# A change to a kernel

A Trainium2 kernel in Tile. Each change is traced through the code before it is run; then its result is given, and at the end why.

## The inputs

From the reference program:

~~~python
D_MODEL = 1024
BATCH = 1
SEQ = 1024
DEPTH = 2
HEAD_DIM = 64
N_GROUPS = 4
GROUP_WIDTH = D_MODEL // N_GROUPS
N_GROUP_HEADS = GROUP_WIDTH // HEAD_DIM
N_IN_SLICES = 13
D_IN = N_IN_SLICES * GROUP_WIDTH
D_FF = 4 * D_MODEL
CONV_WIDTH = 4
RG_LRU_C = 8.0
RET_CHUNK = 128
HGRN_CHUNK = 64
SB_BLOCK = 128
ROPE_BASE = 10000.0
LN_EPS = 1e-5
NORM_EPS = 1e-6
GATE_FLOOR = 1e-30
DEEPNORM_ALPHA = (2 * DEPTH) ** 0.25
DEEPNORM_BETA = (8 * DEPTH) ** -0.25
kernel_name = "hybrid_rglru_retention_stickbreak_hgrn2"
_drawn_inputs = setup_inputs
def setup_inputs(seed: int = 0) -> dict:
    key = jax.random.key(seed)
    ks = jax.random.split(key, 24)
    f32 = jnp.float32
    nrm = lambda k, shape, s: jax.random.normal(k, shape, f32) * s
    lam_u = jax.random.uniform(ks[10], (DEPTH, GROUP_WIDTH), f32, minval=0.9, maxval=0.999)
    lam_p = lam_u ** (1.0 / RG_LRU_C)
    return {
        "x": jax.random.normal(ks[0], (BATCH, SEQ, D_MODEL), f32),
        "ln_in_g": 1.0 + nrm(ks[1], (D_MODEL,), 0.02),
        "ln_in_b": nrm(ks[2], (D_MODEL,), 0.02),
        "w_in": nrm(ks[3], (DEPTH, D_MODEL, D_IN), D_MODEL ** -0.5),
        "conv_w": nrm(ks[4], (DEPTH, CONV_WIDTH, GROUP_WIDTH), CONV_WIDTH ** -0.5),
        "conv_b": nrm(ks[5], (DEPTH, GROUP_WIDTH), 0.02),
        "rg_wa": nrm(ks[6], (DEPTH, N_GROUP_HEADS, HEAD_DIM, HEAD_DIM), HEAD_DIM ** -0.5),
        "rg_ba": nrm(ks[7], (DEPTH, N_GROUP_HEADS, HEAD_DIM), 0.1),
        "rg_wx": nrm(ks[8], (DEPTH, N_GROUP_HEADS, HEAD_DIM, HEAD_DIM), HEAD_DIM ** -0.5),
        "rg_bx": nrm(ks[9], (DEPTH, N_GROUP_HEADS, HEAD_DIM), 0.1),
        "rg_lambda": jnp.log(lam_p) - jnp.log1p(-lam_p),
        "ret_norm_g": 1.0 + nrm(ks[11], (DEPTH, GROUP_WIDTH), 0.02),
        "hgrn_lb_logits": nrm(ks[12], (DEPTH, GROUP_WIDTH), 0.5),
        "hgrn_norm_g": 1.0 + nrm(ks[13], (DEPTH, GROUP_WIDTH), 0.02),
        "w_out": nrm(ks[14], (DEPTH, D_MODEL, D_MODEL), D_MODEL ** -0.5 * DEEPNORM_BETA),
        "ln1_g": 1.0 + nrm(ks[15], (DEPTH, D_MODEL), 0.02),
        "ln1_b": nrm(ks[16], (DEPTH, D_MODEL), 0.02),
        "w_up": nrm(ks[17], (DEPTH, D_MODEL, D_FF), D_MODEL ** -0.5),
        "w_down": nrm(ks[18], (DEPTH, D_FF, D_MODEL), D_FF ** -0.5 * DEEPNORM_BETA),
        "ln2_g": 1.0 + nrm(ks[19], (DEPTH, D_MODEL), 0.02),
        "ln2_b": nrm(ks[20], (DEPTH, D_MODEL), 0.02),
    }
def setup_inputs(seed=0):
    import zlib
    import numpy as np
    out = dict(_drawn_inputs(seed))
    spreads = {}
    factors = {'conv_b': 3.026, 'rg_ba': 8.0, 'rg_bx': 8.0, 'ret_norm_g': 8.0, 'hgrn_norm_g': 8.0}
    for name, (base, spread) in spreads.items():
        noise = np.random.default_rng([zlib.crc32(name.encode()), seed]).standard_normal(out[name].shape)
        drawn = base * np.exp(spread * noise) if base else spread * noise
        out[name] = __import__('jax').numpy.asarray(drawn.astype(out[name].dtype))
    for name, factor in factors.items():
        out[name] = (out[name] * factor).astype(out[name].dtype)
    return out
~~~

## The kernel

This version passes the check below. Parts that the changes do not touch are left out, as marked.

~~~python
from contextlib import ExitStack, nullcontext
import numpy as np
import concourse.bass as bass
import concourse.tile as tile
from concourse import mybir
from concourse._compat import with_exitstack
F32 = mybir.dt.float32
F32R = mybir.dt.float32r
BF16 = mybir.dt.bfloat16
U8 = mybir.dt.uint8
I32 = mybir.dt.int32
AF = mybir.ActivationFunctionType
ALU = mybir.AluOpType
AX = mybir.AxisListType
P = 128
S = 1024
DM = 1024
DEPTH = 2
KT = DM // P
NT = S // P
GW = 256
NH = 4
DH = 64
DFF = 4096
LN_EPS = 1e-5
NORM_EPS = 1e-6
GATE_FLOOR = 1e-30
ALPHA = (2 * DEPTH) ** 0.25
LEVELS = (1, 2, 4, 8, 16, 32)
NRAW, NW, NM, NZ = 2, 4, 13, 13
NPG, NPS, NPT, NPO = 3, 2, 2, 1
(A_X, A_G, R_Q, R_K, R_V, R_G, S_Q, S_K, S_V, D_Q, D_F, D_V, D_G) = range(13)
R_CW, R_CB, R_BA, R_BX, R_LAM, R_RG, R_HG, R_LB, N_ROWS = 0, 16, 20, 24, 28, 32, 36, 40, 44
@with_exitstack
def trunk_kernel(ctx, tc, x, ln_in_g, ln_in_b, w_in, conv_w, conv_b, rg_wa, rg_ba, rg_wx, rg_bx, rg_lambda,
# ... lines 36 to 38 left out
    V, A, T = nc.vector, nc.scalar, nc.tensor
    cpool = ctx.enter_context(tc.tile_pool(name="const", bufs=1))
    big = ctx.enter_context(tc.tile_pool(name="big", bufs=1))
    mid = ctx.enter_context(tc.tile_pool(name="mid", bufs=1))
    sm = ctx.enter_context(tc.tile_pool(name="small", bufs=8))
    pg = ctx.enter_context(tc.tile_pool(name="pg", bufs=NPG, space=bass.MemoryType.PSUM))
    pm = ctx.enter_context(tc.tile_pool(name="pm", bufs=1, space=bass.MemoryType.PSUM))
    dpool = ctx.enter_context(tc.tile_pool(name="spill", bufs=1, space=bass.MemoryType.DRAM))
    AHEAD = 3
    FIRST = ((0, 1), (1, 2), (2, 4), (4, 6), (6, 8))
    PROD = lambda s, n: t_m(s, n)
    def t_act(dt, shape, nm):
        return big.tile(shape, dt, tag="act", name=nm, bufs=8)
    def t_raw(nm):
        return big.tile([P, 1024], F32, tag="wraw", name=nm, bufs=NRAW)
    def t_w(nm):
        return big.tile([P, 1024], F32R, tag="w", name=nm, bufs=2 * NW)
    def t_z(shape, nm, dt=F32):
        return big.tile(shape, dt, tag="z", name=nm, bufs=NZ)
    def t_u(dt, shape, nm):
        return big.tile(shape, dt, tag="u", name=nm, bufs=4)
    def t_m(shape, nm):
        return mid.tile(shape, F32, tag="m", name=nm, bufs=NM)
    def t_s(shape, nm):
        return sm.tile(shape, F32, tag="s", name=nm, bufs=10)
    def p_g():
        return pg.tile([P, 512], F32, tag="g", name="pg")
    def p_s():
        return pm.tile([P, 512], F32, tag="s", name="ps", bufs=NPS)
    def p_t():
        return pm.tile([P, 512], F32, tag="t", name="pt", bufs=NPT)
    def p_o():
        return pm.tile([P, 512], F32, tag="o", name="po", bufs=NPO)
    def weave(*gens):
        gens = list(gens)
        while gens:
            gens = [g for g in gens if next(g, g) is not g]
    def boost():
        return tc.high_priority()
    K = {}
    K["eps"] = cpool.tile([P, 1], F32, name="eps")
    V.memset(K["eps"], LN_EPS)
    A.activation(t_s([P, 1], "warm"), K["eps"], AF.Sqrt)
    def bcast_rows(vec):
        t = t_z([P, DM], "lnp")
        nc.sync.dma_start(out=t, in_=vec.rearrange("(o d) -> o d", o=1).to_broadcast([P, DM]))
        return t
    def rsqrt_small(var, scale, eps, n, nm):
        ve = t_s([P, n], nm + "ve")
        V.tensor_scalar(out=ve, in0=var, scalar1=scale, scalar2=eps, op0=ALU.mult, op1=ALU.add)
        r, t = t_s([P, n], nm + "r"), t_s([P, n], nm + "t")
        V.tensor_scalar(out=r.bitcast(I32), in0=ve.bitcast(I32), scalar1=1, scalar2=None, op0=ALU.logical_shift_right)
        V.tensor_scalar(out=r.bitcast(I32), in0=r.bitcast(I32), scalar1=-1.0, scalar2=float(0x5F3759DF),
                        op0=ALU.mult, op1=ALU.add)
        for _ in range(3):
            V.tensor_tensor(out=t, in0=r, in1=r, op=ALU.mult)
            V.scalar_tensor_tensor(out=t, in0=t, scalar=-0.5, in1=ve, op0=ALU.mult, op1=ALU.mult)
            V.scalar_tensor_tensor(out=r, in0=t, scalar=1.5, in1=r, op0=ALU.add, op1=ALU.mult)
        return r
    def ln_stats(zs):
        n = len(zs)
        st, mv = t_s([P, n, 2, 6], "lnst"), t_s([P, n, 2], "lnmv")
        for i, z in enumerate(zs):
            for j in range(2):
                V.bn_stats(out=st[:, i, j, :], in_=z[:, 512 * j:512 * j + 512])
# ... lines 104 to 106 left out
        A.activation(r, var, AF.Sqrt, bias=K["eps"])
        V.tensor_scalar(out=ve, in0=var, scalar1=LN_EPS, scalar2=-0.5, op0=ALU.add, op1=ALU.mult)
        V.reciprocal(out=r, in_=r)
        V.tensor_tensor(out=t, in0=r, in1=r, op=ALU.mult)
        V.tensor_tensor(out=t, in0=t, in1=ve, op=ALU.mult)
        V.scalar_tensor_tensor(out=r, in0=t, scalar=1.5, in1=r, op0=ALU.add, op1=ALU.mult)
        return mv[:, :, 0], r
    def ln_unit(zs):
        mean, r = ln_stats(zs)
        for i, z in enumerate(zs):
            V.tensor_scalar(out=z, in0=z, scalar1=mean[:, i:i + 1], scalar2=r[:, i:i + 1], op0=ALU.subtract,
                            op1=ALU.mult)
    def ln_full(z, gb, bb, dst, last, eng):
        mean, r = ln_stats([z])
        if last:
            for i in range(2):
                c = slice(512 * i, 512 * i + 512)
                V.scalar_tensor_tensor(out=z[:, c], in0=z[:, c], scalar=mean, in1=gb[:, c], op0=ALU.subtract,
                                       op1=ALU.mult)
                V.scalar_tensor_tensor(out=z[:, c], in0=z[:, c], scalar=r, in1=bb[:, c], op0=ALU.mult, op1=ALU.add)
                nc.sync.dma_start(out=dst[:, c], in_=z[:, c])
        else:
            nb = t_s([P, 1], "lnnb")
            V.scalar_tensor_tensor(out=nb, in0=mean, scalar=-1.0, in1=r, op0=ALU.mult, op1=ALU.mult)
            A.activation(z, z, AF.Identity, scale=r, bias=nb)
            eng.tensor_tensor(out=z, in0=z, in1=gb, op=ALU.mult)
            nc.gpsimd.tensor_tensor(out=z, in0=z, in1=bb, op=ALU.add)
            nc.sync.dma_start(out=dst, in_=z)
    class Act:
        def __init__(self, nm):
            self.hi = [[None] * 2 for _ in range(2)]
            self.lo = [[None] * 2 for _ in range(2)]
            self.nm = nm
        def alloc(self, half, g):
            if self.hi[half][g] is None:
                self.hi[half][g] = t_act(F32R, [P, 4, 512], f"{self.nm}h{half}{g}")
                self.lo[half][g] = t_act(F32R, [P, 4, 512], f"{self.nm}l{half}{g}")
            return self.hi[half][g], self.lo[half][g]
        def get(self, which, kt, half):
            return (self.hi if which == 0 else self.lo)[half][kt // 4][:, kt % 4, :]
    def to_act(act, zs, nt, gcol, bcol):
        half, o, n = nt // 4, (nt % 4) * P, len(zs)
        kn = 4 // n
        for g in range(KT // kn):
            pt = p_t().rearrange("p (k c) -> p k c", k=kn)
            h32 = t_m([P, kn, n * P], "h32")
            for j in range(kn):
                k = kn * g + j
                for i in range(n):
                    T.transpose(pt[:, j, i * P:(i + 1) * P], zs[i][:, k * P:(k + 1) * P], ident)
                if n == 1 and j % 2:
                    V.tensor_scalar(out=h32[:, j, :], in0=pt[:, j, :], scalar1=gcol[:, k:k + 1],
                                    scalar2=bcol[:, k:k + 1], op0=ALU.mult, op1=ALU.add)
                else:
                    A.activation(h32[:, j, :], pt[:, j, :], AF.Identity, scale=gcol[:, k:k + 1], bias=bcol[:, k:k + 1])
            k0 = kn * g
            hi, lo = act.alloc(half, k0 // 4)
            hs, ls = [t[:, k0 % 4:k0 % 4 + kn, o:o + n * P] for t in (hi, lo)]
            A.activation(hs, h32, AF.Copy)
            V.tensor_tensor(out=ls, in0=h32, in1=hs.bitcast(F32), op=ALU.subtract)
    def split_w(raw, nm):
        hi, lo = t_w(nm + "h"), t_w(nm + "l")
        with boost():
            A.activation(hi, raw, AF.Copy)
            V.tensor_tensor(out=lo, in0=raw, in1=hi.bitcast(F32), op=ALU.subtract)
        return hi, lo
    def load_cols(w, cols, nm):
        parts = []
        for g in range(2):
            raw = t_raw(nm)
            rv = raw.rearrange("p (k c) -> p k c", k=4)
            o = 0
            for c0, n in cols:
                nc.sync.dma_start(out=rv[:, :, o:o + n],
                                  in_=w[512 * g:512 * g + 512, c0:c0 + n].rearrange("(k p) c -> p k c", p=P))
                o += n
            hi, lo = [t.rearrange("p (k c) -> p k c", k=4) for t in split_w(raw, nm)]
            parts += [(hi[:, k, :], lo[:, k, :]) for k in range(4)]
        return parts
    def load_rows(w, r0, nm):
        raw = t_raw(nm)
        nc.sync.dma_start(out=raw, in_=w[r0:r0 + P, :])
        return split_w(raw, nm)
    def mm3(ps, pairs):
        n = len(pairs)
        for i, ((ah, al), (bh, bl)) in enumerate(pairs):
            T.matmul(ps, ah, bh, start=(i == 0), stop=False)
            T.matmul(ps, ah, bl, start=False, stop=False)
            T.matmul(ps, al, bh, start=False, stop=(i == n - 1))
    def mm3_on(ps, pairs, first):
        n = len(pairs)
        for i, ((ah, al), (bh, bl)) in enumerate(pairs):
            for j, (a, b) in enumerate(((ah, bh), (ah, bl), (al, bh))):
                T.matmul(ps, a, b, start=(first and i == 0 and j == 0), stop=(i == n - 1 and j == 2),
                         skip_group_check=not first)
    def gemm_cm(w, mt, act, half):
        ps = p_g()
        c = slice(mt * P, mt * P + P)
        mm3(ps, [((w[k][0][:, c], w[k][1][:, c]), (act.get(0, k, half), act.get(1, k, half))) for k in range(KT)])
        return ps
    def gemm_tm(ps, w, act, nt):
        half, t = nt // 4, slice((nt % 4) * P, (nt % 4) * P + P)
        mm3(ps, [((act.get(0, k, half)[:, t], act.get(1, k, half)[:, t]), w[k])
                 for k in range(KT)])
    def gemm_tm_pair(w, act, pr):
        ps = p_g().rearrange("p (t c) -> p t c", t=2)
        for i in range(2):
            gemm_tm(ps[:, i, :], w, act, 2 * pr + i)
        return ps
    def rows_to_cols(col, rows):
        n = rows.shape[0]
        pt = p_t()
        T.transpose(pt[:, :n], rows, ident[:n, :n])
        A.activation(col, pt[:, :n], AF.Copy)
    def load_ln_params(nm, g, b, eng):
        g, b = [ap.rearrange("(r p) -> r p", p=P) if len(ap.shape) == 1 else ap.rearrange("l (k p) -> (l k) p", p=P)
                for ap in (g, b)]
        n = g.shape[0]
        rows = t_m([2 * n, P], "lnrow")
        for i, ap in enumerate((g, b)):
            eng.dma_start(out=rows[n * i:n * i + n, :], in_=ap)
        col = cpool.tile([P, 2 * n], F32, name=nm)
        rows_to_cols(col, rows)
        return col[:, :n], col[:, n:]
    def load_params():
        rows = t_m([N_ROWS, P], "prow")
        for r0, ap in ((R_CW, conv_w.rearrange("l w (k p) -> (l w k) p", p=P)),
                       (R_CB, conv_b.rearrange("l (k p) -> (l k) p", p=P)),
                       (R_BA, rg_ba.rearrange("l (k h) j -> (l k) (h j)", h=2)),
                       (R_BX, rg_bx.rearrange("l (k h) j -> (l k) (h j)", h=2)),
                       (R_LAM, rg_lambda.rearrange("l (k p) -> (l k) p", p=P)),
                       (R_RG, ret_norm_g.rearrange("l (k p) -> (l k) p", p=P)),
# ... lines 239 to 241 left out
        col = cpool.tile([P, N_ROWS], F32, name="pcol")
        rows_to_cols(col, rows)
        lam = col[:, R_LAM:R_LAM + 4]
        cf = cpool.tile([P, 2, 4], F32, name="cf")
        e = t_s([P, 4], "e")
        A.activation(e, lam, AF.Abs)
        A.activation(e, e, AF.Exp, scale=-1.0)
        V.tensor_scalar(out=e, in0=e, scalar1=1.0, scalar2=None, op0=ALU.add)
        A.activation(e, e, AF.Ln)
        V.scalar_tensor_tensor(out=e, in0=lam, scalar=0.0, in1=e, op0=ALU.min, op1=ALU.subtract)
        V.tensor_scalar(out=cf[:, 0, :], in0=e, scalar1=8.0, scalar2=0.0, op0=ALU.mult, op1=ALU.min)
        V.tensor_scalar(out=cf[:, 1, :], in0=cf[:, 0, :], scalar1=-1.0, scalar2=None, op0=ALU.mult)
        lg = col[:, R_LB:R_LB + 4].rearrange("p (l k) -> p l k", l=2)
        mx = t_s([P, 2], "mx")
        V.tensor_tensor(out=mx, in0=lg[:, 0, :], in1=lg[:, 1, :], op=ALU.max)
# ... lines 257 to 261 left out
        V.tensor_tensor(out=sme, in0=ex[:, 0, :], in1=ex[:, 1, :], op=ALU.add)
        V.reciprocal(out=sme, in_=sme)
        for l in range(2):
            V.tensor_tensor(out=ex[:, l, :], in0=ex[:, l, :], in1=sme, op=ALU.mult)
        lb = cpool.tile([P, 2, 2, 2], F32, name="lb")
        V.tensor_tensor(out=lb[:, 0, 0, :], in0=ex[:, 0, :], in1=ex[:, 0, :], op=ALU.subtract)
        V.tensor_tensor(out=lb[:, 0, 1, :], in0=ex[:, 0, :], in1=ex[:, 1, :], op=ALU.add)
        V.tensor_tensor(out=lb[:, 0, 1, :], in0=lb[:, 0, 1, :], in1=ex[:, 0, :], op=ALU.subtract)
        V.tensor_scalar(out=lb[:, 1], in0=lb[:, 0], scalar1=-1.0, scalar2=1.0, op0=ALU.mult, op1=ALU.add)
        return col, cf, lb
    def seg(s, kt=None):
        return [(s * GW, GW)] if kt is None else [(s * GW + kt * P, P)]
    def proj_d(l, act, vt, gt):
        def spread(dst, ps, pr, fn):
            pv = ps.rearrange("p t (hp h e) -> p t hp h e", hp=2, h=2)
            c0 = 4 * (pr % 2)
            dv = dst[pr // 2][:, c0:c0 + 4].rearrange("p (t par) hp e -> p t par hp e", par=2)
            for par in range(2):
                for h in range(2):
                    fn(dv[DH * h:DH * h + DH, :, par], pv[DH * par:DH * par + DH, :, :, h, :])
        def silu(d, s_):
            A.activation(d, s_, AF.Sigmoid)
            V.tensor_tensor(out=d, in0=s_, in1=d, op=ALU.mult)
# ... lines 285 to 293 left out
    def mixer_d(l, act, vt, gt):
# ... lines 295 to 312 left out
        def unit(hp, half, q, k, f, state):
# ... lines 314 to 317 left out
            def pairs():
                for c in range(8):
                    for h in range(2):
                        yield c, hr[h], slice(c * DH, (c + 1) * DH)
            def scores():
                ps = p_s().rearrange("p (c t) -> p c t", c=8)
                for c, r, cs in pairs():
                    T.matmul(ps[r, c, :], k[r, cs], q[r, cs], start=True, stop=True)
                return ps
            def sums(prod, n):
                ps = p_s()[:, :n]
                T.matmul(ps, K["ones"], prod[:, :n], start=True, stop=True)
                return ps
# ... lines 331 to 393 left out
            if half == 0:
                V.memset(st[:, 0, :], 0.0)
                s_out = sm.tile([P, DH], F32, tag="dso", name="dso", bufs=2)
# ... lines 397 to 436 left out
    def mixer_c(l, act):
        vt = t_u(F32, [P, 8, 256], "cv")
        def proj_v():
            w = load_cols(w_in[l], seg(S_V), "wc")
            for pr in range(4):
                A.activation(vt[:, 2 * pr:2 * pr + 2, :], gemm_tm_pair(w, act, pr), AF.Copy)
# ... lines 443 to 463 left out
        def block(hp, nb, q, k, po):
            L = (nb + 1) * P
# ... lines 466 to 505 left out
        def pair(hp, q, k):
            for half in range(2):
                po = p_o()
                for nb in range(4 * half, 4 * half + 4):
                    block(hp, nb, q, k, po)
                A.activation(y[:, hp, half * 512:half * 512 + 512], po, AF.Copy)
        q0, k0 = proj_qk(0)
# ... lines 513 to 520 left out
    def proj_b(l, act, which, dst):
        for s in which:
            i = (s - R_Q) % 2
            w = load_cols(w_in[l], seg(s), "wb")
            for pr in range(4):
                ps = gemm_tm_pair(w, act, pr)
                d = dst[pr][:, i]
                if s == R_G:
                    A.activation(d, ps, AF.Sigmoid)
                    V.tensor_tensor(out=d, in0=ps, in1=d, op=ALU.mult)
                else:
                    A.activation(d, ps, AF.Copy)
# ... lines 533 to 545 left out
    def mixer_b(l, qk, vg, y):
        st = sm.tile([P, 2, P], F32, tag="bst", name="bst", bufs=1)
# ... lines 548 to 609 left out
    def proj_a(l, act):
        xs, gs = [], []
        for kt in range(2):
            w = load_cols(w_in[l], seg(A_X, kt) + seg(A_G, kt), "wa")
            xa, g = t_z([P, S], "axa"), t_z([P, S], "ag")
            for half in range(2):
                hs = slice(512 * half, 512 * half + 512)
                A.activation(xa[:, hs], gemm_cm(w, 0, act, half), AF.Copy)
                A.activation(g[:, hs], gemm_cm(w, 1, act, half), AF.Gelu_apprx_tanh)
            xs.append(xa), gs.append(g)
        return xs, gs
    def mixer_a(l, xs, gs, y):
# ... lines 622 to 629 left out
        def pc(row, kt):
            return col[:, row + 2 * l + kt:row + 2 * l + kt + 1]
        def unit(kt, half):
# ... lines 633 to 635 left out
            def cw(w):
                return col[:, R_CW + 8 * l + 2 * w + kt:R_CW + 8 * l + 2 * w + kt + 1]
# ... lines 638 to 662 left out
            if half == 0:
                hs[kt] = sm.tile([P, 1], F32, tag="ahs", name="ahs", bufs=2)
# ... lines 665 to 669 left out
    def cload(nm, ap, dt=F32):
        K[nm] = cpool.tile(list(ap.shape), dt, name=nm)
        if dt == F32:
            nc.scalar.dma_start(out=K[nm], in_=ap)
        else:
            t = t_m(list(ap.shape), "c32")
            nc.scalar.dma_start(out=t, in_=ap)
            V.tensor_copy(K[nm], t)
    spill = dpool.tile([NT, P, DM], F32, name="spill")
    resid = dpool.tile([NT, P, DM], F32, name="resid")
    def residual_rows(g, b):
        r = bcast_rows(g), bcast_rows(b)
        for t in r:
            V.tensor_scalar(out=t, in0=t, scalar1=ALPHA, scalar2=None, op0=ALU.mult)
        return r
    def residual(z, gb, bb):
        V.tensor_tensor(out=z, in0=z, in1=gb, op=ALU.mult)
        V.tensor_tensor(out=z, in0=z, in1=bb, op=ALU.add)
    def residual_spilled(g, b):
        r = t_u(F32, [P, 2, DM], "rgb")
        for i, v in enumerate((g, b)):
            nc.gpsimd.dma_start(out=r[:, i], in_=v.rearrange("(o d) -> o d", o=1).to_broadcast([P, DM]))
        V.tensor_scalar(out=r, in0=r, scalar1=ALPHA, scalar2=None, op0=ALU.mult)
        for nt in range(NT):
            for j in range(2):
                c = slice(512 * j, 512 * j + 512)
                t = t_m([P, 512], "rs")
                nc.gpsimd.dma_start(out=t, in_=spill[nt][:, c])
                residual(t, r[:, 0, c], r[:, 1, c])
                nc.gpsimd.dma_start(out=resid[nt][:, c], in_=t)
    act = Act("x0")
    zs = [t_z([P, DM], "z") for _ in range(NT)]
    def load_x(nt):
        nc.sync.dma_start(out=zs[nt], in_=x[0, nt * P:(nt + 1) * P, :])
    ident = cpool.tile([P, P], F32, name="ident")
# ... lines 705 to 709 left out
    first = proj_d(0, act, vt, gt)
    next(first)
    for nt in range(2, NT):
# ... lines 713 to 722 left out
    ln1 = load_ln_params("lnc1", ln1_g, ln1_b, nc.gpsimd)
    ln2 = load_ln_params("lnc2", ln2_g, ln2_b, nc.gpsimd)
    res_g, res_b = ln_in_g, ln_in_b
    K["col"], K["cf"], K["lb"] = load_params()
    cload("diag", c_diag)
    K["ones"] = cpool.tile([P, P], F32, name="ones")
# ... lines 729 to 736 left out
    K["zero"] = cpool.tile([P, 1], F32, name="zero")
    V.memset(K["zero"], 0.0)
    for l in range(DEPTH):
# ... lines 740 to 745 left out
        ys[2] = mixer_c(l, act)
        qk = [t_z([P, 2, 2, 256], f"bqk{i}") for i in range(4)]
        proj_b(l, act, (R_Q, R_K), qk)
        rotary(qk)
        vg = [t_z([P, 2, 2, 256], f"bvg{i}") for i in range(4)]
        proj_b(l, act, (R_V,), vg)
        xs, gs = proj_a(l, act)
        ys[0] = t_u(F32, [P, 2, S], "ya")
        with boost():
            mixer_a(l, xs, gs, ys[0])
        proj_b(l, act, (R_G,), vg)
        ya = Act("y")
        def split_y(g, t0, n):
            half, o = t0 // 512, t0 % 512
            hi, lo = ya.alloc(half, g // 2)
            ks = slice(2 * (g % 2), 2 * (g % 2) + 2)
            src = ys[g][:, :, t0:t0 + n]
            A.activation(hi[:, ks, o:o + n], src, AF.Copy)
            V.tensor_tensor(out=lo[:, ks, o:o + n], in0=src, in1=hi[:, ks, o:o + n].bitcast(F32), op=ALU.subtract)
        for half in range(2):
            for g in (3, 2, 0):
                split_y(g, 512 * half, 512)
        ys[1] = t_u(F32, [P, 2, S], "yb")
        with boost():
            for pr, _ in enumerate(mixer_b(l, qk, vg, ys[1])):
                split_y(1, 256 * pr, 256)
        if dbg is not None and l == dbg[0]:
            for g in range(4):
                nc.sync.dma_start(out=dbg[1][g], in_=ys[g])
        zs = []
        for nt in range(NT):
            z = t_z([P, DM], "z")
            nc.sync.dma_start(out=z, in_=resid[nt])
            zs.append(z)
        gb, bb = residual_rows(ln1_g[l], ln1_b[l])
        act = Act("m")
        for cqs in ((0, 1), (2,), (3,)):
            ws = [load_cols(w_out[l], [(cq * 256, 256)], "wo") for cq in cqs]
            for nt in range(NT):
                for i, cq in enumerate(cqs):
                    ps = p_g()[:, :256]
                    gemm_tm(ps, ws[i], ya, nt)
                    zc = zs[nt][:, cq * 256:cq * 256 + 256]
                    V.tensor_tensor(out=zc, in0=zc, in1=ps, op=ALU.add)
                if cqs[-1] == 3 and nt % 2:
                    ln_unit(zs[nt - 1:nt + 1])
                    to_act(act, zs[nt - 1:nt + 1], nt - 1, *[c[:, 8 * l:8 * l + 8] for c in ln1])
        for z in zs:
            residual(z, gb, bb)
        nxt = Act("x") if l + 1 < DEPTH else None
        NCH = DFF // 512
        def up_chunk(c, sink):
            wu = [None, None]
            for i, half in ((0, 0), (1, 0), (0, 1), (1, 1)) if c == 0 else ((0, 0), (0, 1), (1, 0), (1, 1)):
                if wu[i] is None:
                    wu[i] = load_cols(w_up[l], [(c * 512 + i * 256, 256)], "wu")
                for f in range(2):
                    sink(i, half, f, gemm_cm(wu[i], f, act, half))
        def chunk_fast(c):
            base = [[[None] * 2 for _ in range(2)] for _ in range(2)]
            def sink(i, half, f, ps):
                r, u = t_m([P, 512], "mr"), t_m([P, 512], "mu")
                A.activation(r, ps, AF.Relu)
                V.tensor_tensor(out=u, in0=ps, in1=r, op=ALU.mult)
                base[half][i][f] = u
            up_chunk(c, sink)
            raw = [[None] * 2 for _ in range(2)]
            def load_b(j, k):
                raw[j][k] = t_z([P, 2, 512], f"wd{j}{k}")
                r0 = c * 512 + 256 * j
                nc.sync.dma_start(out=raw[j][k], in_=w_down[l][r0:r0 + 256, 512 * k:512 * k + 512].rearrange(
                    "(f p) d -> p f d", p=P))
            for jk in ((0, 0), (1, 0), (0, 1), (1, 1)):
                load_b(*jk)
            (a11, a12), (a21, a22) = base
            (b11, b12), (b21, b22) = raw
            def op_a(src):
                t = t_u(F32R, [P, 2, 2, 512], "sa")
                for f in range(2):
                    A.activation(t[:, 0, f], src[f], AF.Copy)
                    V.tensor_tensor(out=t[:, 1, f], in0=src[f], in1=t[:, 0, f].bitcast(F32), op=ALU.subtract)
                return t
            def op_b(src):
                hi, lo = split_w(src.rearrange("p f d -> p (f d)"), "wd")
                return [t.rearrange("p (f d) -> p f d", f=2) for t in (hi, lo)]
            def sub(out, x, y):
                V.tensor_tensor(out=out, in0=x, in1=y, op=ALU.subtract)
            def product(a, b, bank, first, *sums):
                for i in range(4):
                    t = slice(i * P, i * P + P)
                    ps = bank(i)
                    mm3_on(ps, [((a[:, 0, f, t], a[:, 1, f, t]), (b[0][:, f, :], b[1][:, f, :])) for f in range(2)], first)
                    for th, d in sums:
                        zc = zs[4 * th + i][:, 512 * d:512 * d + 512]
                        V.tensor_tensor(out=zc, in0=zc, in1=ps, op=ALU.add)
            x = [p_s(), p_s(), p_t(), p_t()]
            fresh = lambda i: p_g()
            product(op_a(a11), op_b(b11), lambda i: x[i], True, (0, 0))
            product(op_a(a12), op_b(b21), fresh, True, (0, 0))
            s1 = t_z([P, 2, 512], "s1")
            for f in range(2):
                V.tensor_tensor(out=s1[:, f], in0=a21[f], in1=a22[f], op=ALU.add)
            sv = [s1[:, 0], s1[:, 1]]
            sub(b11, b12, b11)
            product(op_a(sv), op_b(b11), fresh, True, (1, 1), (0, 1))
            for f in range(2):
                sub(sv[f], sv[f], a11[f])
            sub(b11, b22, b11)
            product(op_a(sv), op_b(b11), lambda i: x[i], False, (0, 1))
            for f in range(2):
                sub(a21[f], a11[f], a21[f])
            sub(b12, b22, b12)
            product(op_a(a21), op_b(b12), lambda i: x[i], False, (1, 1))
            sub(b21, b21, b11)
            product(op_a(a22), op_b(b21), lambda i: x[i], False, (1, 0))
            for f in range(2):
                sub(a12[f], a12[f], sv[f])
            product(op_a(a12), op_b(b22), fresh, True, (0, 1))
        def chunk_last(c):
            us = [(t_u(F32R, [P, 2, S], "uh"), t_u(F32R, [P, 2, S], "ul")) for _ in range(2)]
            def sink(i, half, f, ps):
                ru = t_z([P, 2, 512], "mru")
                r, u = ru[:, 0], ru[:, 1]
                A.activation(r, ps, AF.Relu)
                V.tensor_tensor(out=u, in0=ps, in1=r, op=ALU.mult)
                s = slice(half * 512, half * 512 + 512)
                uh, ul = us[i]
                A.activation(uh[:, f, s], u, AF.Copy)
                V.tensor_tensor(out=ul[:, f, s], in0=u, in1=uh[:, f, s].bitcast(F32), op=ALU.subtract)
            up_chunk(c, sink)
            if nxt is None:
                gb, bb = bcast_rows(ln2_g[l]), bcast_rows(ln2_b[l])
            ws = [load_rows(w_down[l], c * 512 + i * P, "wd") for i in range(4)]
            for nt in range(NT):
                t = slice(nt * P, nt * P + P)
                for n in range(2):
                    ps = p_g()
                    o = slice(n * 512, n * 512 + 512)
                    mm3(ps, [((us[i][0][:, f, t], us[i][1][:, f, t]), (ws[2 * i + f][0][:, o], ws[2 * i + f][1][:, o]))
                             for i in range(2) for f in range(2)])
                    zc = zs[nt][:, o]
                    with boost() if nxt is None and nt == NT - 1 else nullcontext():
                        V.tensor_tensor(out=zc, in0=zc, in1=ps, op=ALU.add)
                if nxt is None:
                    with boost() if nt == NT - 1 else nullcontext():
                        ln_full(zs[nt], gb, bb, out[0, nt * P:(nt + 1) * P, :], nt == NT - 1,
                                nc.gpsimd if nt % 2 else V)
                elif nt % 2:
                    zp = zs[nt - 1:nt + 1]
                    ln_unit(zp)
                    to_act(nxt, zp, nt - 1, *[c[:, 8 * l:8 * l + 8] for c in ln2])
                    for i in range(2):
                        nc.sync.dma_start(out=spill[nt - 1 + i], in_=zp[i])
        for c in range(NCH - 1):
            chunk_fast(c)
        chunk_last(NCH - 1)
        act = nxt
        res_g, res_b = ln2_g[l], ln2_b[l]
def constants():
    f32 = np.float32
    ident = np.eye(P, dtype=f32)
    neg = np.where(np.arange(P)[None, :] < np.arange(P)[:, None], 0.0, -1e30).astype(f32)
    i = np.arange(DH)
    lm = np.zeros((P, len(LEVELS), DH), f32)
    for n, m in enumerate(LEVELS):
        kb, qb = i[:, None] // m, i[None, :] // m
        lm[:, n, :] = np.tile((qb % 2 == 1) & (kb == qb - 1), (2, 1))
    lm[:, 0, :32] = np.tile(i[:, None] == 2 * i[None, :32], (2, 1))
    lm[:, 1, :] = np.tile((i[:, None, None, None] == 4 * i[None, None, :16, None] + i[None, :2, None, None])
                          & (i[None, None, None, :2] >= 0), (2, 1, 1, 1)).reshape(P, DH)
    diag = np.tile(np.eye(DH, dtype=f32), (2, 1))
    lg = np.log1p(-np.exp2(-5.0 - np.arange(NH))).astype(f32).astype(np.float64)
    pos = np.arange(P, dtype=np.float64)
    dec = np.where(pos[:, None, None] <= pos[None, None, :], np.exp(-P * lg)[None, :, None], 0.0).astype(f32)
    dec = np.ascontiguousarray(dec.reshape(P, 2, 2, P).transpose(0, 2, 1, 3))
    gam = np.exp(P * lg).astype(f32)
    gcol = np.zeros((P, 2), f32)
    for h in range(NH):
        gcol[DH * (h % 2):DH * (h % 2) + DH, h // 2] = gam[h]
    inv = np.power(10000.0, -np.arange(0, DH, 2) / DH).astype(f32)
    ang = (np.arange(S, dtype=f32)[:, None] * inv[None, :]).astype(f32).astype(np.float64)
    cs = np.stack([np.cos(ang), np.sin(ang)])
    qd, kd = np.exp(lg[None, :] * (pos[:, None] + 1)), np.exp(lg[None, :] * (P - 1 - pos[:, None])) / 8.0
    rot = np.zeros((4, 2, P, 2, 2, NH, 32), f32)
    for pr in range(4):
        for t in range(2):
            c = cs[:, (2 * pr + t) * P:(2 * pr + t + 1) * P, :]
            for w, d in enumerate((qd, kd)):
                rot[pr, w, :, :, t] = np.einsum("ypd,ph->pyhd", c, d)
    rot = rot.reshape(4, 2, P, 2, 8, 32)
    return dict(c_ident=ident, c_neg16=neg, c_lmask=lm, c_diag=diag,
                c_decay=dec, c_rot=rot, c_gam=gcol)
_INS = ['x', 'ln_in_g', 'ln_in_b', 'w_in', 'conv_w', 'conv_b', 'rg_wa', 'rg_ba', 'rg_wx', 'rg_bx', 'rg_lambda',
        'ret_norm_g', 'hgrn_lb_logits', 'hgrn_norm_g', 'w_out', 'ln1_g', 'ln1_b', 'w_up', 'w_down', 'ln2_g', 'ln2_b']
_OUTS = [((1, S, DM), 'float32')]
TCARGS = dict(schedule_with_timeline_sim=True)
def kernel(**inputs):
    import concourse.bacc as _bacc
    from concourse.bass_utils import run_bass_kernel_spmd as _run
    nc = _bacc.Bacc("TRN2", target_bir_lowering=False, num_devices=1, dynamic_dma_scratch_size=1024)
    arrays, args = {}, []
    given = {name: np.ascontiguousarray(inputs[name]) for name in _INS}
    given.update(constants())
    for name, a in given.items():
        arrays[f"in_{name}_dram"] = a
        args.append(nc.dram_tensor(f"in_{name}_dram", a.shape, mybir.dt.from_np(a.dtype), kind="ExternalInput").ap())
    for i, (shape, dtype) in enumerate(_OUTS):
        dt = mybir.dt.from_np(np.dtype(dtype))
        args.append(nc.dram_tensor(f"out_{i}_dram", shape, dt, kind="ExternalOutput").ap())
# ... lines 955 to 959 left out
~~~

## The check

Each version is built for the chip and then run in the instruction-level simulator with its race detector on. The run must end, and the outputs must be finite and agree with the reference within bounds. A version can fail by a data race, a semaphore race, a deadlock, NaN or inf, wrong values, a read of memory that it has not written, or a refusal by the build. The simulator fills memory that was never written with NaN and refuses most reads of bytes that still belong to an earlier tile. Tile gives a tile its slot at its first write; tiles of one tag take their slots in the order in which the code first writes them, while other ready work may be reordered; a deadlock over slots is found when the kernel is built.

## Change 1, to the kernel above

~~~diff
--- before.py
+++ after.py
@@ -144,14 +144,18 @@
             return self.hi[half][g], self.lo[half][g]
         def get(self, which, kt, half):
             return (self.hi if which == 0 else self.lo)[half][kt // 4][:, kt % 4, :]
-    def to_act(act, zs, nt, gcol, bcol):
+    def to_act(act, zs, nt, gcol, bcol, keep=None):
         half, o, n = nt // 4, (nt % 4) * P, len(zs)
         kn = 4 // n
         for g in range(KT // kn):
             pt = p_t().rearrange("p (k c) -> p k c", k=kn)
-            h32 = t_m([P, kn, n * P], "h32")
+            k0 = kn * g
+            if keep is None:
+                h32 = t_m([P, kn, n * P], "h32")
+            else:
+                h32 = keep[half][k0 // 4][:, k0 % 4:k0 % 4 + kn, o:o + n * P]
             for j in range(kn):
-                k = kn * g + j
+                k = k0 + j
                 for i in range(n):
                     T.transpose(pt[:, j, i * P:(i + 1) * P], zs[i][:, k * P:(k + 1) * P], ident)
                 if n == 1 and j % 2:
@@ -159,7 +163,6 @@
                                     scalar2=bcol[:, k:k + 1], op0=ALU.mult, op1=ALU.add)
                 else:
                     A.activation(h32[:, j, :], pt[:, j, :], AF.Identity, scale=gcol[:, k:k + 1], bias=bcol[:, k:k + 1])
-            k0 = kn * g
             hi, lo = act.alloc(half, k0 // 4)
             hs, ls = [t[:, k0 % 4:k0 % 4 + kn, o:o + n * P] for t in (hi, lo)]
             A.activation(hs, h32, AF.Copy)
@@ -779,6 +782,7 @@
             zs.append(z)
         gb, bb = residual_rows(ln1_g[l], ln1_b[l])
         act = Act("m")
+        keep = [[t_u(F32, [P, 4, 512], f"f{h}{g}") for g in range(2)] for h in range(2)]
         for cqs in ((0, 1), (2,), (3,)):
             ws = [load_cols(w_out[l], [(cq * 256, 256)], "wo") for cq in cqs]
             for nt in range(NT):
@@ -789,93 +793,236 @@
                     V.tensor_tensor(out=zc, in0=zc, in1=ps, op=ALU.add)
                 if cqs[-1] == 3 and nt % 2:
                     ln_unit(zs[nt - 1:nt + 1])
-                    to_act(act, zs[nt - 1:nt + 1], nt - 1, *[c[:, 8 * l:8 * l + 8] for c in ln1])
-        for z in zs:
-            residual(z, gb, bb)
+                    to_act(act, zs[nt - 1:nt + 1], nt - 1, *[c[:, 8 * l:8 * l + 8] for c in ln1], keep)
         nxt = Act("x") if l + 1 < DEPTH else None
         NCH = DFF // 512
-        def up_chunk(c, sink):
+        class Quarter:
+            def __init__(self, nm, parts):
+                if parts:
+                    self.parts = [t_m([P, 512], nm) for _ in range(2)]
+                    self.ops = self.parts
+                else:
+                    t = big.tile([P, 2, 512], F32, tag="w", name=nm, bufs=2 * NW)
+                    self.parts = [t[:, f] for f in range(2)]
+                    self.ops = [t]
+            def by(self, fn, *others):
+                if len(self.ops) == 1 and all(isinstance(o, Quarter) is False or len(o.ops) == 1 for o in others):
+                    fn(self.ops[0], *[o.ops[0] if isinstance(o, Quarter) else o for o in others])
+                else:
+                    for f in range(2):
+                        fn(self.parts[f], *[o.parts[f] if isinstance(o, Quarter) else o[:, f] for o in others])
+        def square(q):
+            q.by(lambda t: A.activation(t, t, AF.Relu))
+            q.by(lambda t: A.activation(t, t, AF.Square))
+        def sub(out, x, y):
+            V.tensor_tensor(out=out, in0=x, in1=y, op=ALU.subtract)
+        def add(out, x, y):
+            V.tensor_tensor(out=out, in0=x, in1=y, op=ALU.add)
+        def run(steps):
+            steps[0][0]()
+            for i, (_, work) in enumerate(steps):
+                if i + 1 < len(steps):
+                    steps[i + 1][0]()
+                work()
+        def up_plain(c):
+            base = [[Quarter(f"u{i}{j}", True) for j in range(2)] for i in range(2)]
             wu = [None, None]
-            for i, half in ((0, 0), (1, 0), (0, 1), (1, 1)) if c == 0 else ((0, 0), (0, 1), (1, 0), (1, 1)):
-                if wu[i] is None:
-                    wu[i] = load_cols(w_up[l], [(c * 512 + i * 256, 256)], "wu")
+            for j, half in ((0, 0), (1, 0), (0, 1), (1, 1)):
+                if wu[j] is None:
+                    wu[j] = load_cols(w_up[l], [(c * 512 + j * 256, 256)], "wu")
                 for f in range(2):
-                    sink(i, half, f, gemm_cm(wu[i], f, act, half))
-        def chunk_fast(c):
-            base = [[[None] * 2 for _ in range(2)] for _ in range(2)]
-            def sink(i, half, f, ps):
-                r, u = t_m([P, 512], "mr"), t_m([P, 512], "mu")
-                A.activation(r, ps, AF.Relu)
-                V.tensor_tensor(out=u, in0=ps, in1=r, op=ALU.mult)
-                base[half][i][f] = u
-            up_chunk(c, sink)
-            raw = [[None] * 2 for _ in range(2)]
-            def load_b(j, k):
-                raw[j][k] = t_z([P, 2, 512], f"wd{j}{k}")
+                    u = base[half][j].parts[f]
+                    A.activation(u, gemm_cm(wu[j], f, act, half), AF.Relu)
+                    A.activation(u, u, AF.Square)
+            return base
+        sd = [[dpool.tile([P, 4, 512], F32R, name=f"sd{l}{i}{p}") for p in range(2)] for i in range(4)]
+        def sums_of_input():
+            (f11, f12), (f21, f22) = keep
+            for j in range(2):
+                v11, v12, v21, v22 = [t[:, 2 * j:2 * j + 2, :] for t in (f11, f12, f21, f22)]
+                def put(i, src):
+                    hi, lo = [t_z([P, 2, 512], f"sx{p}", F32R) for p in range(2)]
+                    A.activation(hi, src, AF.Copy)
+                    sub(lo, src, hi.bitcast(F32))
+                    for p, t in enumerate((hi, lo)):
+                        nc.gpsimd.dma_start(out=sd[i][p][:, 2 * j:2 * j + 2, :], in_=t)
+                add(v22, v21, v22)
+                put(0, v22)
+                sub(v22, v22, v11)
+                put(1, v22)
+                sub(v21, v11, v21)
+                put(2, v21)
+                sub(v12, v12, v22)
+                put(3, v12)
+        def fetch(i, alloc):
+            ts = [alloc(F32R, [P, 4, 512], f"s{i}{p}") for p in range(2)]
+            for p in range(2):
+                nc.gpsimd.dma_start(out=ts[p], in_=sd[i][p])
+            return ts
+        def act_pair(half, g):
+            return [act.hi[half][g], act.lo[half][g]]
+        def up_steps(c, fixed, moving, done):
+            base = [[None] * 2 for _ in range(2)]
+            x, y, z_ = [], [], []
+            b, op = {}, {}
+            def load(j, k):
+                t = t_raw(f"wu{j}{k}").rearrange("p (k c) -> p k c", k=4) if j == 0 else t_z([P, 4, 256], f"wu{j}{k}")
+                r0, c0 = 512 * j, c * 512 + 256 * k
+                nc.sync.dma_start(out=t, in_=w_up[l][r0:r0 + 512, c0:c0 + 256].rearrange("(k p) c -> p k c", p=P))
+                b[j, k] = t
+            def split(t):
+                hi, lo = split_w(t.rearrange("p k c -> p (k c)"), "wu")
+                op["w"] = [v.rearrange("p (k c) -> p k c", k=4) for v in (hi, lo)]
+            def prods(w, xs, banks, first):
+                for f in range(2):
+                    fs = slice(f * P, f * P + P)
+                    mm3_on(banks[f], [((w[0][:, k, fs], w[1][:, k, fs]), (xs[0][:, k, :], xs[1][:, k, :]))
+                                      for k in range(4)], first)
+            def ev(fn):
+                for f in range(2):
+                    fn(f)
+            def step(prep, xs, banks, first, after):
+                w = []
+                def p_():
+                    prep()
+                    w.append(op["w"])
+                def r_():
+                    prods(w[0], xs(), banks(), first)
+                    after()
+                return p_, r_
+            def t_new(i, j):
+                base[i][j] = Quarter(f"u{i}{j}", False)
+                return base[i][j].parts
+            def p1():
+                for jk in ((0, 0), (0, 1), (1, 1), (1, 0)):
+                    load(*jk)
+                split(b[0, 0])
+            def p5():
+                sub(b[0, 0], b[0, 1], b[0, 0])
+                split(b[0, 0])
+            def p6():
+                sub(b[0, 0], b[1, 1], b[0, 0])
+                split(b[0, 0])
+            def p7():
+                sub(b[0, 1], b[1, 1], b[0, 1])
+                split(b[0, 1])
+            def p4():
+                sub(b[1, 0], b[1, 0], b[0, 0])
+                split(b[1, 0])
+            def a1():
+                t = t_new(0, 0)
+                ev(lambda f: A.activation(t[f], x[f], AF.Copy))
+            def a5():
+                t = t_new(1, 1)
+                ev(lambda f: A.activation(t[f], y[f], AF.Copy))
+                moving[0] = fetch(3, t_act)
+            def a6():
+                t = t_new(0, 1)
+                ev(lambda f: A.activation(t[f], x[f], AF.Copy))
+            def sum_square(i, j, banks):
+                t = base[i][j].parts
+                ev(lambda f: add(t[f], t[f], banks[f]))
+                square(base[i][j])
+                done(i, j)
+            def a3():
+                if c + 1 < NCH:
+                    moving[0] = fetch(0, t_act)
+                sum_square(0, 1, y)
+            def a4():
+                t = t_new(1, 0)
+                ev(lambda f: A.activation(t[f], x[f], AF.Relu))
+                base[1][0].by(lambda t: A.activation(t, t, AF.Square))
+                done(1, 0)
+            def fresh(banks, *allocs):
+                def f_():
+                    banks.extend(a() for a in allocs)
+                    return banks
+                return f_
+            return base, [
+                step(p1, lambda: act_pair(0, 0), fresh(x, p_g, p_g), True, a1),
+                step(p5, lambda: moving[0], fresh(y, p_t, p_t), True, a5),
+                step(p6, lambda: fixed[0], lambda: x, False, a6),
+                step(lambda: split(b[1, 0]), lambda: act_pair(0, 1), fresh(z_, p_g, p_o), True, lambda: sum_square(0, 0, z_)),
+                step(p7, lambda: fixed[1], lambda: x, False, lambda: sum_square(1, 1, x)),
+                step(lambda: split(b[1, 1]), lambda: moving[0], lambda: y, False, a3),
+                step(p4, lambda: act_pair(1, 1), lambda: x, False, a4)]
+        def down_steps(c, base):
+            b, op, s_ = {}, {}, []
+            x = []
+            def load(j, k):
+                t = t_raw(f"wd{j}{k}").rearrange("p (f d) -> p f d", f=2) if j == 0 else t_z([P, 2, 512], f"wd{j}{k}")
                 r0 = c * 512 + 256 * j
-                nc.sync.dma_start(out=raw[j][k], in_=w_down[l][r0:r0 + 256, 512 * k:512 * k + 512].rearrange(
-                    "(f p) d -> p f d", p=P))
-            for jk in ((0, 0), (1, 0), (0, 1), (1, 1)):
-                load_b(*jk)
-            (a11, a12), (a21, a22) = base
-            (b11, b12), (b21, b22) = raw
-            def op_a(src):
-                t = t_u(F32R, [P, 2, 2, 512], "sa")
+                nc.sync.dma_start(out=t, in_=w_down[l][r0:r0 + 256, 512 * k:512 * k + 512].rearrange("(f p) d -> p f d", p=P))
+                b[j, k] = t
+            def prep(a, w):
+                av = []
                 for f in range(2):
-                    A.activation(t[:, 0, f], src[f], AF.Copy)
-                    V.tensor_tensor(out=t[:, 1, f], in0=src[f], in1=t[:, 0, f].bitcast(F32), op=ALU.subtract)
-                return t
-            def op_b(src):
-                hi, lo = split_w(src.rearrange("p f d -> p (f d)"), "wd")
-                return [t.rearrange("p (f d) -> p f d", f=2) for t in (hi, lo)]
-            def sub(out, x, y):
-                V.tensor_tensor(out=out, in0=x, in1=y, op=ALU.subtract)
-            def product(a, b, bank, first, *sums):
-                for i in range(4):
-                    t = slice(i * P, i * P + P)
-                    ps = bank(i)
-                    mm3_on(ps, [((a[:, 0, f, t], a[:, 1, f, t]), (b[0][:, f, :], b[1][:, f, :])) for f in range(2)], first)
-                    for th, d in sums:
-                        zc = zs[4 * th + i][:, 512 * d:512 * d + 512]
-                        V.tensor_tensor(out=zc, in0=zc, in1=ps, op=ALU.add)
-            x = [p_s(), p_s(), p_t(), p_t()]
-            fresh = lambda i: p_g()
-            product(op_a(a11), op_b(b11), lambda i: x[i], True, (0, 0))
-            product(op_a(a12), op_b(b21), fresh, True, (0, 0))
-            s1 = t_z([P, 2, 512], "s1")
-            for f in range(2):
-                V.tensor_tensor(out=s1[:, f], in0=a21[f], in1=a22[f], op=ALU.add)
-            sv = [s1[:, 0], s1[:, 1]]
-            sub(b11, b12, b11)
-            product(op_a(sv), op_b(b11), fresh, True, (1, 1), (0, 1))
-            for f in range(2):
-                sub(sv[f], sv[f], a11[f])
-            sub(b11, b22, b11)
-            product(op_a(sv), op_b(b11), lambda i: x[i], False, (0, 1))
-            for f in range(2):
-                sub(a21[f], a11[f], a21[f])
-            sub(b12, b22, b12)
-            product(op_a(a21), op_b(b12), lambda i: x[i], False, (1, 1))
-            sub(b21, b21, b11)
-            product(op_a(a22), op_b(b21), lambda i: x[i], False, (1, 0))
-            for f in range(2):
-                sub(a12[f], a12[f], sv[f])
-            product(op_a(a12), op_b(b22), fresh, True, (0, 1))
-        def chunk_last(c):
-            us = [(t_u(F32R, [P, 2, S], "uh"), t_u(F32R, [P, 2, S], "ul")) for _ in range(2)]
-            def sink(i, half, f, ps):
-                ru = t_z([P, 2, 512], "mru")
-                r, u = ru[:, 0], ru[:, 1]
-                A.activation(r, ps, AF.Relu)
-                V.tensor_tensor(out=u, in0=ps, in1=r, op=ALU.mult)
-                s = slice(half * 512, half * 512 + 512)
-                uh, ul = us[i]
-                A.activation(uh[:, f, s], u, AF.Copy)
-                V.tensor_tensor(out=ul[:, f, s], in0=u, in1=uh[:, f, s].bitcast(F32), op=ALU.subtract)
-            up_chunk(c, sink)
+                    hi, lo = [mid.tile([P, 512], F32R, tag="m", name=f"sa{p}", bufs=NM) for p in range(2)]
+                    src = a.parts[f] if isinstance(a, Quarter) else a[:, f]
+                    A.activation(hi, src, AF.Copy)
+                    sub(lo, src, hi.bitcast(F32))
+                    av.append((hi, lo))
+                hi, lo = split_w(w.rearrange("p f d -> p (f d)"), "wd")
+                op["a"], op["w"] = av, [v.rearrange("p (f d) -> p f d", f=2) for v in (hi, lo)]
+            def step(pre, operands, bank, first, *sums):
+                got = []
+                def p_():
+                    pre()
+                    prep(*operands())
+                    got.append((op["a"], op["w"]))
+                def r_():
+                    a, w = got[0]
+                    if not x:
+                        x.extend((p_s(), p_s(), p_t(), p_t()))
+                    for i in range(4):
+                        t = slice(i * P, i * P + P)
+                        ps = x[i] if bank == "x" else p_g()
+                        mm3_on(ps, [((a[f][0][:, t], a[f][1][:, t]), (w[0][:, f, :], w[1][:, f, :])) for f in range(2)], first)
+                        for th, d in sums:
+                            zc = zs[4 * th + i][:, 512 * d:512 * d + 512]
+                            add(zc, zc, ps)
+                return p_, r_
+            def loads():
+                for jk in ((0, 0), (1, 0), (0, 1), (1, 1)):
+                    load(*jk)
+            def p5():
+                s_.append(t_z([P, 2, 512], "s1"))
+                base[1][0].by(lambda u, v, s: add(s, u, v), base[1][1], s_[0])
+                sub(b[0, 0], b[0, 1], b[0, 0])
+            def p6():
+                base[0][0].by(lambda u, s: sub(s, s, u), s_[0])
+                sub(b[0, 0], b[1, 1], b[0, 0])
+            def p3():
+                base[0][1].by(lambda u, s: sub(u, u, s), s_[0])
+            def p7():
+                base[1][0].by(lambda u, v: sub(u, v, u), base[0][0])
+                sub(b[0, 1], b[1, 1], b[0, 1])
+            def p4():
+                sub(b[1, 0], b[1, 0], b[0, 0])
+            nop = lambda: None
+            return [
+                step(loads, lambda: (base[0][0], b[0, 0]), "x", True, (0, 0)),
+                step(nop, lambda: (base[0][1], b[1, 0]), "f", True, (0, 0)),
+                step(p5, lambda: (s_[0], b[0, 0]), "f", True, (1, 1), (0, 1)),
+                step(p6, lambda: (s_[0], b[0, 0]), "x", False, (0, 1)),
+                step(p3, lambda: (base[0][1], b[1, 1]), "f", True, (0, 1)),
+                step(p7, lambda: (base[1][0], b[0, 1]), "x", False, (1, 1)),
+                step(p4, lambda: (base[1][1], b[1, 0]), "x", False, (1, 0))]
+        def last_down(c, us):
             if nxt is None:
                 gb, bb = bcast_rows(ln2_g[l]), bcast_rows(ln2_b[l])
-            ws = [load_rows(w_down[l], c * 512 + i * P, "wd") for i in range(4)]
+            ws = []
+            for i in range(4):
+                r0 = c * 512 + i * P
+                if i == 2:
+                    raw = t_raw("wd")
+                    nc.sync.dma_start(out=raw, in_=w_down[l][r0:r0 + P, :])
+                    hi, lo = [t_z([P, 1024], f"wd{p}", F32R) for p in range(2)]
+                    A.activation(hi, raw, AF.Copy)
+                    sub(lo, raw, hi.bitcast(F32))
+                    ws.append((hi, lo))
+                else:
+                    ws.append(load_rows(w_down[l], r0, "wd"))
             for nt in range(NT):
                 t = slice(nt * P, nt * P + P)
                 for n in range(2):
@@ -896,9 +1043,29 @@
                     to_act(nxt, zp, nt - 1, *[c[:, 8 * l:8 * l + 8] for c in ln2])
                     for i in range(2):
                         nc.sync.dma_start(out=spill[nt - 1 + i], in_=zp[i])
-        for c in range(NCH - 1):
-            chunk_fast(c)
-        chunk_last(NCH - 1)
+        base = up_plain(0)
+        for z in zs:
+            residual(z, gb, bb)
+        sums_of_input()
+        moving = [None]
+        fixed = [fetch(1, t_u), fetch(2, t_u)]
+        moving[0] = fetch(0, t_act)
+        steps = down_steps(0, base)
+        for c in range(1, NCH - 1):
+            base, up = up_steps(c, fixed, moving, lambda i, j: None)
+            steps += up + down_steps(c, base)
+        us = []
+        def done(i, j):
+            if not us:
+                us.extend([(t_u(F32R, [P, 2, S], "uh"), t_u(F32R, [P, 2, S], "ul")) for _ in range(2)])
+            t, cols = base_last[i][j], slice(i * 512, i * 512 + 512)
+            for f in range(2):
+                hi, lo = us[j][0][:, f, cols], us[j][1][:, f, cols]
+                A.activation(hi, t.parts[f], AF.Copy)
+                sub(lo, t.parts[f], hi.bitcast(F32))
+        base_last, up = up_steps(NCH - 1, fixed, moving, done)
+        run(steps + up)
+        last_down(NCH - 1, us)
         act = nxt
         res_g, res_b = ln2_g[l], ln2_b[l]
 def constants():
~~~

### Trace

1. The diff, hunk by hunk.
   - `to_act` gains `keep=None`. With `keep`, `h32` is a slice of a kept tile instead of a `t_m` tile, and `k0` moves up.
   - `keep` is four `t_u` tiles [P,4,512] (tag u, 4 slots).
   - `residual` moves from before the up-projection to after `up_plain(0)`.
   - New are `Quarter` (tag m or tag w), `up_plain`, the DRAM tiles `sd`, `sums_of_input` (tag z), and `fetch` (tags u, act).
   - `up_steps` uses tags wraw, z, w and PSUM g, t, o. `down_steps` uses m, w, z, wraw and PSUM s, t, g.
   - `last_down` puts its third weight pair in z. `run` issues the prep of step n+1 before the work of step n.

2. `to_act` with `keep`. For the pair nt=2, half=0, o=256, kn=2. Trip g=0 has k0=0 and fills `keep[0][0][:,0:2,256:512]`; g=1 fills planes 2:4; g=2 moves to `keep[0][1]`. The pair nt=6 has half=1, o=256. All four tiles are covered over 4 planes and 512 columns before `sums_of_input`. The shape [P,2,256] equals that of `hs`. Is a stale name left? `k = k0 + j` replaces the old expression with the same value.

3. Slots of u. The four `ys` tiles are last read by `split_y` (the `dbg` copy apart), before the first `to_act`, so `keep` gets 4 slots of 8 KiB, the size of the former `sa`. `fetch(1, t_u)` and `fetch(2, t_u)` want 4 slots, freed when `put` has read the kept tiles. In the last chunk `done(0,0)` runs after work 4 and writes `us[0]`. `fixed[0]` was last read in work 3, so two slots are free. `done(1,1)` follows the matmuls on `fixed[1]` and writes `us[1]`. The count never exceeds 4.

4. Slots of act. `Act("m")` holds all 8. Does `fetch(0, t_act)` block for ever? The up steps use `act_pair(0,0)`, `(0,1)` and `(1,1)`; pair (1,0) is last read by `up_plain`. Two slots are therefore free. `a5` fetches sum 3 after work 2 has issued its reads of sum 0, and `a3` fetches sum 0 after work 6. `if c + 1 < NCH` stops that at c=7. Two slots suffice on every trip.

5. Does `dpool.tile(..., name=f"sd{l}{i}{p}")` with bufs=1 collapse into one slot? `load_ln_params` makes two live `cpool` tiles under one variable `col`, told apart only by `name=nm`, in a bufs=1 pool. The name separates them, and the sd names all differ.

6. DMA of F32R. The Trainium skill's DMA page says that a float32r destination always casts and that a cast must be issued from GpSimd. Both transfers use `nc.gpsimd.dma_start`. Planes 0:2 and 2:4 of every `sd[i][p]` are written before `fetch` reads them, and Tile orders DRAM tiles as it does `spill`.

7. The algebra of up, with A=kept halves, B=weights.
   - `sums_of_input` gives S1=A21+A22, S2=S1-A11, S3=A11-A21, S4=A12-S2, each put before its source is overwritten.
   - Step 1: x=P1, copied to t00. Step 2: `b[0,0]`=B12-B11 with S1, y=P5, copied to t11. Step 3: T2=B22-T1 with S2, x=P1+P6, copied to t01.
   - Step 4: z_=A12·B21, so t00 becomes C11. Step 5: T3 with S3, x=U3, and t11=P5+U3=C22.
   - Step 6: y=P5+S4·B22, and t01=U2+P5+P3=C12. Step 7: `b[1,0]`=B21-T2 with A22, x=U3-P4=C21.
   
   All four are right. Each is passed through Relu and Square, equal to the former `ps*relu(ps)`.

8. The algebra of down keeps the old products in a new order. P3 now precedes P7 and reads S4=`base[0][1]`-S2 while `s_` still holds S2; p7 then forms S3 from `base[0][0]`, which p6 only read. `by` with two parts passes `o[:, f]` for `s_[0]`; with one op it passes whole tiles of equal shape.

9. PSUM. Are the x sums cleared by another group's start? x is two whole g banks in up, and s,s,t,t in down; live tiles do not share a bank, and `first` is False on continuations. Up needs g 2+1, t 2, o 1; down work comes wholly before or after up work, so t is passed on cleanly. The adds take one PSUM input, which the Trainium skill's PSUM page allows on VectorE.

10. Slots of w (8). At the preparation of down step 1, the up-7 pair, the down-1 pair and three quarters make 7; `a4` adds t10 for 8. Preparation of down 2 comes after work up-7, whose matmuls free two slots: 4 quarters + 4 = 8. Quarters of chunk c have their last reads by preparation 7 of down, before the next chunk's t00 in work 1. Nothing waits on a later allocation.

11. Slots of m (13). In chunk 0 `base` holds 8; preparation 1 adds 4, for 12. Preparation 2 wants 4 more before work 1 is written: 16. Is that a cycle? Work 1 takes no m tile; its matmuls need only preparation 1's operands, weight pair 1 and banks s, s, t, t. It is ready work that may go ahead, and then frees 4. The same holds for preparation 3 against work 2, whose g banks are freed by adds on `zs`. No edge runs from work n back to preparation n+1. Later chunks hold only 8 in m. It closes on the stated reordering, though it is the tightest place.

12. Slots of z (13) and wraw (2). `zs` takes 8; `gb`, `bb` make 10 until `residual`, and `put` takes pairs. Up then holds 2, down 2 plus `s1`, with their last reads in preparation before the next loads: at most 11. `last_down` holds 8+2+2=12. The wraw tiles are last read in preparation 7 (`sub(b[1, 0], b[1, 0], b[0, 0])`) before the next chunk loads.

13. Late binding. `operands` reads `base[0][0]` in preparation of down 1, before work up-7; t00 was made and squared by work 4. `base[1][0]` is first needed in preparation 3, after `a4`. `base_last` is bound before `run`. `us[j]` with columns `i*512` matches `ws[2*i+f]` in `last_down`.

14. Residual timing. `ln_unit` and `to_act` read `zs` before `residual`; all adds of the down products into `zs` come after it. Numerically, up now has one level of sums and differences on split operands, as down already had, so the growth of the rounding error is modest. The Trainium skill does not say how float32r rounds, so the margin cannot be formed here.

15. Weighing. No certain fault was found. The remaining risks are the chunk 0 m tag and the accuracy of the up products. The riskiest new access is preparation 2 on tag m, closed by the fact that work 1 needs only `a, w = got[0]`. The parts left out (mixers, start of the layer) are untouched by name. The forecast is that the version passes.

Verdict before the run: it passes the check (chance of passing: 77 in 100).

### Result

The version passed the check.

## Why change 1 passed

A near version deadlocked:

~~~text
DeadlockException: Deadlock detected!
Tile wd01_6708 (needed by I-6709, InstDMACopy from kernel.py::940) is waiting for a slot of tag 'wraw' of pool 'big' (bufs=2); all of that tag's slots are held by wd00_6704, wu_6424.
Tile wul_6427 (needed by I-6429, InstTensorTensor from kernel.py::174) is waiting for a slot of tag 'w' of pool 'big' (bufs=8); all of that tag's slots are held by u00_6348, wuh_6354, wuh_6360, wuh_6420, wuh_6426, wul_6355, wul_6361, wul_6421.
Tile pg_6511 (needed by I-6512, InstMatmult from kernel.py::196) is waiting for a slot of tag 'g' of pool 'pg' (bufs=3); all of that tag's slots are held by pg_6430, pg_6457, pg_6484.
[cut]
~~~

From that version to this one (the hunks that bear on the fault; 8 others are left out):

~~~diff
--- before.py
+++ after.py
@@ -797,9 +797,22 @@
         nxt = Act("x") if l + 1 < DEPTH else None
         NCH = DFF // 512
-        def t_base(i, j):
-            return big.tile([P, 2, 512], F32, tag="w", name=f"u{i}{j}", bufs=2 * NW)
-        def square(t):
-            A.activation(t, t, AF.Relu)
-            A.activation(t, t, AF.Square)
+        class Quarter:
+            def __init__(self, nm, parts):
+                if parts:
+                    self.parts = [t_m([P, 512], nm) for _ in range(2)]
+                    self.ops = self.parts
+                else:
+                    t = big.tile([P, 2, 512], F32, tag="w", name=nm, bufs=2 * NW)
+                    self.parts = [t[:, f] for f in range(2)]
+                    self.ops = [t]
+            def by(self, fn, *others):
+                if len(self.ops) == 1 and all(isinstance(o, Quarter) is False or len(o.ops) == 1 for o in others):
+                    fn(self.ops[0], *[o.ops[0] if isinstance(o, Quarter) else o for o in others])
+                else:
+                    for f in range(2):
+                        fn(self.parts[f], *[o.parts[f] if isinstance(o, Quarter) else o[:, f] for o in others])
+        def square(q):
+            q.by(lambda t: A.activation(t, t, AF.Relu))
+            q.by(lambda t: A.activation(t, t, AF.Square))
         def sub(out, x, y):
             V.tensor_tensor(out=out, in0=x, in1=y, op=ALU.subtract)
@@ -813,5 +826,5 @@
                 work()
         def up_plain(c):
-            base = [[t_base(i, j) for j in range(2)] for i in range(2)]
+            base = [[Quarter(f"u{i}{j}", True) for j in range(2)] for i in range(2)]
             wu = [None, None]
             for j, half in ((0, 0), (1, 0), (0, 1), (1, 1)):
@@ -819,5 +832,5 @@
                     wu[j] = load_cols(w_up[l], [(c * 512 + j * 256, 256)], "wu")
                 for f in range(2):
-                    u = base[half][j][:, f]
+                    u = base[half][j].parts[f]
                     A.activation(u, gemm_cm(wu[j], f, act, half), AF.Relu)
                     A.activation(u, u, AF.Square)
~~~

The tightest place is tag `w` (`bufs=2 * NW`, 8 slots) inside `up_plain`. Each `load_cols` there makes two split pairs, 4 tiles. Both weights are live at once, because `((0, 0), (1, 0), (0, 1), (1, 1))` returns to `wu[0]` after `wu[1]`: 8 tiles.

The near version also put the quarters in `w` through `t_base`. `u00` is first written after the first product, before `wu[1]` is loaded, so 9 tiles were wanted. The message shows this: `wul_6427` waits while `u00_6348`, the four tiles of the first weight and three of the second hold all 8.

The first weight goes free only after the products of `(0, 1)`. `pg_6511`, likely its second, waits for a bank. `pg_6430`, likely the first product on the second weight, cannot finish without `wul_6427`. `wu_6424`, likely the raw source of that split, keeps its `wraw` slot, so `wd01_6708` waits too.

`Quarter(f"u{i}{j}", True)` moves chunk 0's 8 half-tiles to tag `m` (13 slots), leaving the 8 weight tiles exactly the 8 slots of `w`. Later chunks keep quarters in `w`, but split one pair per step. The deciding rule, a slot taken at first write in code order, comes from the stated check; the message confirms the count.

The trace in hindsight. The pass was forecast; the key count was missing. Step 11 notes that chunk 0's "`base` holds 8" in `m`, the placement that decided it. Step 10 counts `w` for later chunks only and omits the 8 weight tiles of `up_plain`, the place where the near version broke.

Step 12 is false in "The wraw tiles are last read in preparation 7": only `b[0, 0]` is. `b[0, 1]` is last read by the preparation holding `p7`, the fifth of up and the sixth of down. The conclusion stands.

Recounts hold: 7 then 8 in step 10, 12 then 16 in step 11, 11 and 12 in step 12. Step 11 leans on reordering, and the pass settles that the build finds no deadlock there. Step 14's doubt about accuracy is settled for the simulator; on a chip, not run.

To carry over. When long-lived results are put in a tag that also holds operands, count that tag's live tiles in code order in every phase, the one-off first chunk included, where two whole weights may be live together.
